# RMS-norm seams of the trunk: inverse root by Sqrt on ScalarE and reciprocal on VectorE, with an early table load and a reordered closing schedule

A Trainium2 kernel in raw Bass, reviewed for correctness before it was run.

## The reference

~~~python
import math
import jax
import jax.numpy as jnp
from jax import lax
import numpy as np
D_MODEL = 1024
BATCH = 1
SEQ = 128
DEPTH = 2
DEC_BATCH = 1
DEC_SEQ = 1024
PAST_LEN = 128
GRID_W = 64
N_EVEN = (DEPTH + 1) // 2
N_ODD = DEPTH // 2
ATT_WIDTH = D_MODEL // 2
POOL_WIDTH = D_MODEL - ATT_WIDTH
ATT_HEADS = 4
ATT_DH = ATT_WIDTH // (2 * ATT_HEADS)
ATT_DV = 2 * ATT_DH
Q_BLOCK = 128
ROPE_BASE = 10000.0
POOL_WINDOWS = (2, 4, 8, 16)
POOL_GROUP = POOL_WIDTH // len(POOL_WINDOWS)
GLA_HEADS = 4
GLA_DK_TOTAL = D_MODEL // 2
GLA_DV_TOTAL = D_MODEL
GLA_DK = GLA_DK_TOTAL // GLA_HEADS
GLA_DV = GLA_DV_TOTAL // GLA_HEADS
GATE_RANK = 16
GATE_TEMP = 16.0
CHUNK = 64
ODD_IN = 2 * GLA_DK_TOTAL + 2 * GLA_DV_TOTAL + 2 * GATE_RANK
FFN_HIDDEN = ((8 * D_MODEL + 3 * 256 - 1) // (3 * 256)) * 256
EPS = 1e-6
kernel_name = "hybrid_diffattn_pool_gla_prefix_dit_step"
F32 = jnp.float32
def rmsnorm(x, g):
    xf = x.astype(F32)
    y = xf * lax.rsqrt(jnp.mean(xf * xf, axis=-1, keepdims=True) + EPS)
    return (y * g.astype(F32)).astype(x.dtype)
def adaln(cvec, w, b):
    mod = jax.nn.silu(cvec) @ w + b
    return jnp.split(mod, 6, axis=-1)
def modulate(h, shift, scale):
    return h * (1 + scale) + shift
def axial_rope(x, rows, cols):
    half = ATT_DH // 2
    inv = 1.0 / (ROPE_BASE ** (jnp.arange(0, half, 2, dtype=F32) / half))
    def rot(xh, pos):
        ang = pos[:, None] * inv[None, :]
        ang = jnp.concatenate([ang, ang], axis=-1)
        cos = jnp.cos(ang)[None, :, None, None, :].astype(x.dtype)
        sin = jnp.sin(ang)[None, :, None, None, :].astype(x.dtype)
        x1, x2 = jnp.split(xh, 2, axis=-1)
        return xh * cos + jnp.concatenate([-x2, x1], axis=-1) * sin
    return jnp.concatenate([rot(x[..., :half], rows), rot(x[..., half:], cols)], axis=-1)
def diff_lambda(lam_p, layer):
    lp = lam_p.astype(F32)
    lam_init = 0.8 - 0.6 * math.exp(-0.3 * layer)
    lam = jnp.exp(jnp.sum(lp[0] * lp[1])) - jnp.exp(jnp.sum(lp[2] * lp[3])) + lam_init
    return lam, lam_init
def diff_attention(q, k, v, lam):
    B, Tq = q.shape[0], q.shape[1]
    nb = Tq // Q_BLOCK
    qb = q.reshape(B, nb, Q_BLOCK, ATT_HEADS, 2, ATT_DH).transpose(1, 0, 2, 3, 4, 5)
    scale = ATT_DH ** -0.5
    def one_block(qblk):
        s = jnp.einsum('bqhad,bkhad->bhaqk', qblk, k).astype(F32) * scale
        p = jax.nn.softmax(s, axis=-1)
        a = p[:, :, 0] - lam * p[:, :, 1]
        return jnp.einsum('bhqk,bkhv->bqhv', a.astype(v.dtype), v)
    o = lax.map(one_block, qb)
    return o.transpose(1, 0, 2, 3, 4).reshape(B, Tq, ATT_HEADS, ATT_DV)
def multiscale_pool(u, w_pool, pool_scale):
    B, T, C = u.shape
    cs = jnp.concatenate([jnp.zeros((B, 1, C), F32), jnp.cumsum(u.astype(F32), axis=1)], axis=1)
    t = jnp.arange(T)
    outs = []
    for g, w in enumerate(POOL_WINDOWS):
        lo = jnp.clip(t - w // 2, 0, T)
        hi = jnp.clip(t - w // 2 + w, 0, T)
        csg = cs[..., g * POOL_GROUP:(g + 1) * POOL_GROUP]
        cnt = (hi - lo).astype(F32)[None, :, None]
        ug = u[..., g * POOL_GROUP:(g + 1) * POOL_GROUP].astype(F32)
        y = (csg[:, hi] - csg[:, lo]) / cnt - ug
        outs.append(jnp.einsum('btc,cd->btd', y.astype(u.dtype), w_pool[g]))
    return jnp.concatenate(outs, axis=-1) * pool_scale
def even_project(h, w_in):
    B, T, _ = h.shape
    q, k, v, u = jnp.split(h @ w_in, [ATT_WIDTH, 2 * ATT_WIDTH, 3 * ATT_WIDTH], axis=-1)
    q = q.reshape(B, T, ATT_HEADS, 2, ATT_DH)
    k = k.reshape(B, T, ATT_HEADS, 2, ATT_DH)
    v = v.reshape(B, T, ATT_HEADS, ATT_DV)
    return q, k, v, u
def even_output(o, u, lam_init, subln_g, w_pool, pool_scale, w_out):
    B, T = o.shape[0], o.shape[1]
    o = rmsnorm(o, subln_g.reshape(ATT_HEADS, ATT_DV)) * (1.0 - lam_init)
    p = multiscale_pool(u, w_pool, pool_scale)
    return jnp.concatenate([o.reshape(B, T, ATT_WIDTH).astype(p.dtype), p], axis=-1) @ w_out
def gla_chunked(q, k, v, g, s0):
    B, T = q.shape[0], q.shape[1]
    N = T // CHUNK
    def r(a):
        return a.reshape(B, N, CHUNK, GLA_HEADS, a.shape[-1])
    q, k, v, g = r(q), r(k), r(v), r(g)
    b = jnp.cumsum(g, axis=2)
    b_last = b[:, :, -1]
    q_t = q * jnp.exp(b)
    k_t = k * jnp.exp(-b)
    k_end = k * jnp.exp(b_last[:, :, None] - b)
    mask = jnp.tril(jnp.ones((CHUNK, CHUNK), dtype=bool))
    A = jnp.where(mask, jnp.einsum('bnihd,bnjhd->bnhij', q_t, k_t), 0.0)
    o_intra = jnp.einsum('bnhij,bnjhv->bnihv', A, v)
    kv_chunk = jnp.einsum('bnjhd,bnjhv->bnhdv', k_end, v)
    def step(S, xs):
        qc, decay, kv = xs
        o = jnp.einsum('bihd,bhdv->bihv', qc, S)
        return S * decay[..., None] + kv, o
    S, o_inter = lax.scan(step, s0, (q_t.transpose(1, 0, 2, 3, 4),
                                     jnp.exp(b_last).transpose(1, 0, 2, 3),
                                     kv_chunk.transpose(1, 0, 2, 3, 4)))
    o = o_intra + o_inter.transpose(1, 0, 2, 3, 4)
    return o.reshape(B, T, GLA_HEADS, GLA_DV), S
def gla_project(h, w_in, w_gate_up, b_gate):
    B, T, _ = h.shape
    q, k, v, r, gd = jnp.split(h @ w_in, [GLA_DK_TOTAL, 2 * GLA_DK_TOTAL,
                                         2 * GLA_DK_TOTAL + GLA_DV_TOTAL,
                                         2 * GLA_DK_TOTAL + 2 * GLA_DV_TOTAL], axis=-1)
    q = q.reshape(B, T, GLA_HEADS, GLA_DK).astype(F32) * (GLA_DK ** -0.5)
    k = k.reshape(B, T, GLA_HEADS, GLA_DK).astype(F32)
    v = v.reshape(B, T, GLA_HEADS, GLA_DV).astype(F32)
    gates = []
    for d in range(2):
        logit = gd[..., d * GATE_RANK:(d + 1) * GATE_RANK] @ w_gate_up[d] + b_gate[d]
        gates.append((jax.nn.log_sigmoid(logit.astype(F32)) / GATE_TEMP).reshape(B, T, GLA_HEADS, GLA_DK))
    return q, k, v, r, gates
def gla_bidir(q, k, v, gates, s_f0, s_b0):
    o_f, s_f = gla_chunked(q, k, v, gates[0], s_f0)
    fl = lambda a: jnp.flip(a, axis=1)
    o_b, s_b = gla_chunked(fl(q), fl(k), fl(v), fl(gates[1]), s_b0)
    return o_f + fl(o_b), jnp.stack([s_f, s_b], axis=1)
def gla_output(o, r, norm_g, w_out):
    B, T = o.shape[0], o.shape[1]
    o = rmsnorm(o, norm_g.reshape(GLA_HEADS, GLA_DV)).reshape(B, T, GLA_DV_TOTAL).astype(r.dtype)
    return (o * jax.nn.silu(r)) @ w_out
def swiglu(h, w_in, w_out):
    a, b = jnp.split(h @ w_in, 2, axis=-1)
    return (jax.nn.silu(a) * b) @ w_out
def setup_inputs(seed: int = 0) -> dict:
    key = jax.random.key(seed)
    ks = jax.random.split(key, 32)
    def nrm(k, shape, scale):
        return jax.random.normal(k, shape, F32) * scale
    D = D_MODEL
    return {
        "x_prompt": nrm(ks[0], (BATCH, SEQ, D), 1.0),
        "x_sample": nrm(ks[1], (DEC_BATCH, DEC_SEQ, D), 1.0),
        "c": nrm(ks[2], (DEC_BATCH, D), 1.0),
        "cache_attn_k": nrm(ks[3], (DEC_BATCH, N_EVEN, PAST_LEN, ATT_HEADS, 2, ATT_DH), 1.0),
        "cache_attn_v": nrm(ks[4], (DEC_BATCH, N_EVEN, PAST_LEN, ATT_HEADS, ATT_DV), 1.0),
        "state_gla": nrm(ks[5], (DEC_BATCH, N_ODD, 2, GLA_HEADS, GLA_DK, GLA_DV), 0.5),
        "c_ctx": nrm(ks[6], (D,), 1.0),
        "norm1_g": 1.0 + nrm(ks[7], (DEPTH, D), 0.05),
        "norm2_g": 1.0 + nrm(ks[8], (DEPTH, D), 0.05),
        "w_mod": nrm(ks[9], (DEPTH, D, 6 * D), 0.5 * D ** -0.5),
        "b_mod": nrm(ks[10], (DEPTH, 6 * D), 0.02),
        "w_in_even": nrm(ks[11], (N_EVEN, D, 3 * ATT_WIDTH + POOL_WIDTH), D ** -0.5),
        "lam_params": nrm(ks[12], (N_EVEN, 4, ATT_DH), 0.1),
        "subln_g": 1.0 + nrm(ks[13], (N_EVEN, ATT_WIDTH), 0.05),
        "w_pool": nrm(ks[14], (N_EVEN, len(POOL_WINDOWS), POOL_GROUP, POOL_GROUP), POOL_GROUP ** -0.5),
        "pool_scale": 1.0 + nrm(ks[15], (N_EVEN, POOL_WIDTH), 0.1),
        "w_out_even": nrm(ks[16], (N_EVEN, D, D), D ** -0.5),
        "w_in_odd": nrm(ks[17], (N_ODD, D, ODD_IN), D ** -0.5),
        "w_gate_up": nrm(ks[18], (N_ODD, 2, GATE_RANK, GLA_DK_TOTAL), GATE_RANK ** -0.5),
        "b_gate": nrm(ks[19], (N_ODD, 2, GLA_DK_TOTAL), 0.1),
        "gla_norm_g": 1.0 + nrm(ks[20], (N_ODD, GLA_DV_TOTAL), 0.05),
        "w_out_odd": nrm(ks[21], (N_ODD, GLA_DV_TOTAL, D), GLA_DV_TOTAL ** -0.5),
        "w_ffn_in": nrm(ks[22], (DEPTH, D, 2 * FFN_HIDDEN), D ** -0.5),
        "w_ffn_out": nrm(ks[23], (DEPTH, FFN_HIDDEN, D), FFN_HIDDEN ** -0.5),
        "final_g": 1.0 + nrm(ks[24], (D,), 0.05),
    }
def reference(x_prompt, x_sample, c, cache_attn_k, cache_attn_v, state_gla, c_ctx,
              norm1_g, norm2_g, w_mod, b_mod, w_in_even, lam_params, subln_g, w_pool,
              pool_scale, w_out_even, w_in_odd, w_gate_up, b_gate, gla_norm_g, w_out_odd,
              w_ffn_in, w_ffn_out, final_g):
    xp, xs = x_prompt, x_sample
    Bp = xp.shape[0]
    n_lat = xs.shape[1]
    n_rows = n_lat // GRID_W
    rows = jnp.repeat(jnp.arange(n_rows, dtype=F32), GRID_W)
    cols = jnp.tile(jnp.arange(GRID_W, dtype=F32), n_rows)
    ks_new, vs_new, ss_new = [], [], []
    for l in range(DEPTH):
        m_ctx = adaln(c_ctx, w_mod[l], b_mod[l])
        m_lat = [m[:, None, :] for m in adaln(c, w_mod[l], b_mod[l])]
        hp = modulate(rmsnorm(xp, norm1_g[l]), m_ctx[0], m_ctx[1])
        hs = modulate(rmsnorm(xs, norm1_g[l]), m_lat[0], m_lat[1])
        i = l // 2
        if l % 2 == 0:
            lam, lam_init = diff_lambda(lam_params[i], l)
            q, k, v, u = even_project(hp, w_in_even[i])
            o = diff_attention(q, k, v, lam)
            out_p = even_output(o, u, lam_init, subln_g[i], w_pool[i], pool_scale[i], w_out_even[i])
            ks_new.append(k)
            vs_new.append(v)
            q, k, v, u = even_project(hs, w_in_even[i])
            q = axial_rope(q, rows, cols)
            k = axial_rope(k, rows, cols)
            k_all = jnp.concatenate([k, cache_attn_k[:, i].astype(k.dtype)], axis=1)
            v_all = jnp.concatenate([v, cache_attn_v[:, i].astype(v.dtype)], axis=1)
            o = diff_attention(q, k_all, v_all, lam)
            out_s = even_output(o, u, lam_init, subln_g[i], w_pool[i], pool_scale[i], w_out_even[i])
        else:
            q, k, v, r, gates = gla_project(hp, w_in_odd[i], w_gate_up[i], b_gate[i])
            z0 = jnp.zeros((Bp, GLA_HEADS, GLA_DK, GLA_DV), F32)
            o, s_ctx = gla_bidir(q, k, v, gates, z0, z0)
            out_p = gla_output(o, r, gla_norm_g[i], w_out_odd[i])
            ss_new.append(s_ctx)
            q, k, v, r, gates = gla_project(hs, w_in_odd[i], w_gate_up[i], b_gate[i])
            st = state_gla[:, i].astype(F32)
            o, _ = gla_bidir(q, k, v, gates, st[:, 0], st[:, 1])
            out_s = gla_output(o, r, gla_norm_g[i], w_out_odd[i])
        xp = xp + m_ctx[2] * out_p
        xs = xs + m_lat[2] * out_s
        hp = modulate(rmsnorm(xp, norm2_g[l]), m_ctx[3], m_ctx[4])
        hs = modulate(rmsnorm(xs, norm2_g[l]), m_lat[3], m_lat[4])
        xp = xp + m_ctx[5] * swiglu(hp, w_ffn_in[l], w_ffn_out[l])
        xs = xs + m_lat[5] * swiglu(hs, w_ffn_in[l], w_ffn_out[l])
    y_prompt = rmsnorm(xp, final_g)
    y_sample = rmsnorm(xs, final_g)
    new_attn_k = jnp.stack(ks_new, axis=1)
    new_attn_v = jnp.stack(vs_new, axis=1)
    new_gla_state = jnp.stack(ss_new, axis=1)
    return (y_prompt, y_sample, new_attn_k, new_attn_v, new_gla_state)
_drawn_inputs = setup_inputs
def setup_inputs(seed=0):
    import zlib
    import numpy as np
    out = dict(_drawn_inputs(seed))
    spreads = {}
    factors = {'cache_attn_k': 5.096,
     'cache_attn_v': 4.338,
     'state_gla': 8.0,
     'lam_params': 3.79,
     'subln_g': 3.496,
     'pool_scale': 2.696,
     'gla_norm_g': 5.919,
     'norm2_g': 2.883}
    for name, (base, spread) in spreads.items():
        noise = np.random.default_rng([zlib.crc32(name.encode()), seed]).standard_normal(out[name].shape)
        drawn = base * np.exp(spread * noise) if base else spread * noise
        out[name] = jnp.asarray(drawn.astype(out[name].dtype))
    for name, factor in factors.items():
        out[name] = (out[name] * factor).astype(out[name].dtype)
    return out
~~~

## The kernel before

This version passed the check below.

Parts that the change does not touch are left out, as marked.

~~~python
from contextlib import ExitStack
import concourse.bass as bass
from concourse import mybir
F32 = mybir.dt.float32
F32R = mybir.dt.float32r
U32 = mybir.dt.uint32
ALU = mybir.AluOpType
ACT = mybir.ActivationFunctionType
AX_X = mybir.AxisListType.X
P = 128
D = 1024
KT = D // P
CTX = 128
LAT = 1024
T = CTX + LAT
NC = 3
CW = T // NC
EPS = 1e-6
HEADS = 4
HIDDEN = 2816
FFN_PAIRS = HIDDEN // (2 * P)
LAM_INIT = 0.2
DH = 64
WINDOWS = (2, 4, 8, 16)
GCH = 64
NCHUNK = T // GCH
NT = T // P
GATE_TEMP = 16.0
DK_SCALE = float(P) ** -0.5
SHIFT1, SCALE1, GATE1, SHIFT2, SCALE2, GATE2 = range(6)
PAD = 8
PADW = PAD + CTX + 2 * PAD + LAT + PAD
EVEN_TILES = 16
U0, Q0, K0, V0 = 0, 4, 8, 12
MOD_FIRST = 2 * KT
ODD_TILES = 24
GLA_TILES = 8
# ... lines 38 to 43 left out
def build(nc, inp, out):
# ... lines 45 to 47 left out
    XB = 4 * KT * T
    C0 = 6656
    HH0, HL0, X0, W0 = C0, C0 + XB, C0 + 2 * XB, C0 + 3 * XB
    END = nc.sbuf_usable_end - base
# ... lines 52 to 87 left out
    O_OFF = [HH0 + 8 * T * h for h in range(HEADS)]
# ... lines 89 to 95 left out
    xs_dram = nc.dram_tensor("x_spill", [P, KT, T], F32, kind="Internal").ap()
    gla_dram = nc.dram_tensor("gla_spill", [GLA_TILES * HEADS, P, T], F32, kind="Internal").ap()
    nstage = [0]
    semaphores = []
    def stage():
# ... lines 101 to 103 left out
        psum = s.enter_context(nc.psum_tensor(f"ps{k}", [P, 8, 512], F32))
        def sem(name):
            semaphores.append(nc.alloc_semaphore(f"s{k}_{name}"))
# ... lines 107 to 164 left out
    def product(pe, acc, w_hi, w_lo, in_hi, in_lo, first, last, resumed=False):
        pe.matmul(acc, w_hi, in_hi, start=first, stop=False, skip_group_check=resumed)
        pe.matmul(acc, w_hi, in_lo, start=False, stop=False, skip_group_check=resumed)
        return pe.matmul(acc, w_lo, in_hi, start=False, stop=last, skip_group_check=resumed)
    class Seam:
        def __init__(self, sem, k, tag, offset, order, n, layer=None, shift=None, direct=0):
            self.order, self.n, self.layer, self.shift, self.direct = order, n, layer, shift, direct
            k = f"{k}_{tag}"
            sem = lambda name, sem=sem: sem(f"{tag}_{name}")
            self.stat = at(f"stat{k}", [P, NC, CW], F32, offset)
            self.sq = [at(f"sq{k}_{j}", [P, CW], F32, offset + 4 * CW * (NC + j)) for j in range(2)]
            self.squared, self.summed, self.averaged = sem("squared"), sem("summed"), sem("averaged")
            self.logged, self.rooted = sem("logged"), sem("rooted")
            self.scaled, self.high, self.low = sem("scaled"), sem("high"), sem("low")
            added = 0
            self.place, self.adds = {}, {}
            for e, (ft, c) in enumerate(order):
                if c in self.adds:
                    added += 1
                self.adds[c] = added
                self.place[ft, c] = (e, None if self.first(ft, c) else added - 1)
        def first(self, ft, c):
            return next(f for f, b in self.order if b == c) == ft
        def square(self, act, ft, c):
            e, a = self.place[ft, c]
            if a is not None and a >= 2:
                act.wait_ge(self.summed, a - 1)
            dst = self.stat[:, c] if a is None else self.sq[a % 2][:]
            act.activation(dst, x[:, ft, cs[c]], ACT.Square).then_inc(self.squared, 1)
        def total(self, pool, ft, c):
            e, a = self.place[ft, c]
            if a is None or (ft, c) in self.order[len(self.order) - self.direct:]:
                return
            pool.wait_ge(self.squared, e + 1)
            if a:
                pool.wait_ge(self.summed, a)
            pool.tensor_tensor(self.stat[:, c], self.stat[:, c], self.sq[a % 2][:], ALU.add).then_inc(self.summed, 1)
        def mean(self, pe, c, bank):
            direct = [v for v in self.order[len(self.order) - self.direct:] if v[1] == c]
            pe.wait_ge(self.summed, self.adds[c] - len(direct))
            mm = pe.matmul(bank, ones[:], self.stat[:, c], start=True, stop=not direct)
            for v in direct:
                e, a = self.place[v]
                pe.wait_ge(self.squared, e + 1)
                mm = pe.matmul(bank, ones[:], self.sq[a % 2][:], start=False, stop=v == direct[-1])
            mm.then_inc(self.averaged, 1)
        def root(self, act, c, bank):
            self.logarithm(act, c, bank)
            self.power(act, c)
        def logarithm(self, act, c, bank):
            act.wait_ge(self.averaged, c + 1)
            act.activation(self.stat[:, c], bank, ACT.Ln, bias=eps[:], scale=1.0 / D).then_inc(self.logged, 1)
        def power(self, act, c):
            act.wait_ge(self.logged, c + 1)
            act.activation(self.stat[:, c], self.stat[:, c], ACT.Exp, scale=-0.5).then_inc(self.rooted, 1)
        def scale(self, dve, c, kk):
            if kk == 0:
                dve.wait_ge(self.rooted, c + 1)
            for cols, v in pieces[c]:
                loc = slice(cols.start - c * CW, cols.stop - c * CW)
                last = dve.scalar_tensor_tensor(out=hl_f32[:, kk, cols], in0=x[:, kk, cols], scalar=amod[:, self.n, kk, v:v + 1],
                                                in1=self.stat[:, c, loc], op0=ALU.mult, op1=ALU.mult)
            last.then_inc(self.scaled, 1)
        def high_part(self, act, c, kk):
            act.wait_ge(self.scaled, KT * c + kk + 1)
            for cols, v in pieces[c]:
                last = act.activation(hh[:, kk, cols], hl_f32[:, kk, cols], ACT.Identity,
                                      bias=mod[:, self.layer, self.shift * KT + kk, v:v + 1])
            last.then_inc(self.high, 1)
        def low_part(self, dve, c, kk):
            dve.wait_ge(self.high, KT * c + kk + 1)
            for cols, v in pieces[c]:
                last = dve.scalar_tensor_tensor(out=hl[:, kk, cols], in0=hl_f32[:, kk, cols],
                                                scalar=mod[:, self.layer, self.shift * KT + kk, v:v + 1],
                                                in1=hh[:, kk, cols].bitcast(F32), op0=ALU.add, op1=ALU.subtract)
            last.then_inc(self.low, 1)
        def scale_final(self, dve, c, kk):
            if kk == 0:
                dve.wait_ge(self.rooted, c + 1)
            dve.scalar_tensor_tensor(out=hl_f32[:, kk, cs[c]], in0=x[:, kk, cs[c]], scalar=gnorm[:, self.n, kk:kk + 1],
                                     in1=self.stat[:, c], op0=ALU.mult, op1=ALU.mult).then_inc(self.scaled, 1)
        def through(self, dve, c, a, b):
            for kk in range(a, b):
                if kk < KT:
                    self.scale(dve, c, kk)
                if kk >= 2:
                    self.low_part(dve, c, kk - 2)
        def ready(self, pe, c, kk):
            pe.wait_ge(self.low, KT * c + kk + 1)
    class FirstGlaHead:
        def __init__(self):
            TB = 4 * T
# ... lines 257 to 268 left out
        def exps(self, act):
            act.wait_ge(self.sums_in, 16)
            for d in range(2):
                act.activation(self.k_t[:, d], self.q_t[:, d], ACT.Exp, scale=-1.0 / GATE_TEMP).then_inc(self.shrunk, 1)
            for d in range(2):
                ends = self.q_t[:, d].rearrange("p (n c) -> p n c", c=GCH)
                act.activation(self.decay[:, d].unsqueeze(2), ends[:, :, GCH - 1:GCH] if d == 0 else ends[:, :, 0:1], ACT.Exp,
                               scale=1.0 / GATE_TEMP).then_inc(self.decayed, 1)
            act.wait_ge(self.shrunk, 2)
            act.wait_ge(self.decayed, 2)
            for d in range(2):
                act.activation(self.q_t[:, d], self.q_t[:, d], ACT.Exp, scale=1.0 / GATE_TEMP).then_inc(self.grown, 1)
        def keys(self, pool):
            pool.wait_ge(self.qk_in, 16)
# ... lines 283 to 290 left out
    class OddProjection:
        TILES = 6
        PAIRS = 3 * HEADS
        NB = 4
        QK, V, R = range(3)
        GROUPS = [range(2 * g, min(2 * g + 2, NT)) for g in range((NT + 1) // 2)]
        COPIES = 2 * NC + (NT + 1) // 2
        PARTS = 4 * NC + (NT + 1) // 2
        def __init__(self, sem, k, ps, w_dram, ffn):
            self.ps, self.w_dram, self.ffn, self.norm = ps, w_dram, ffn, None
            WB = 4 * D
# ... lines 302 to 424 left out
        def scalar(self, act):
            def z_out_of_psum(h, c):
# ... lines 427 to 432 left out
                for d in range(2):
                    act.activation(self.z[:, d, cs[c]], self.ps[:, 6 + d, 0:CW], ACT.Identity,
                                   bias=bgate[:, d, h:h + 1]).then_inc(self.z_out, 1)
            def softplus(h):
                n = 3 * h
                act.wait_ge(self.z_out, 2 * NC * (h + 1))
                act.activation(self.soft[:], self.z[:], ACT.Abs).then_inc(self.soft_step, 1)
                act.wait_ge(self.soft_step, n + 1)
                act.activation(self.soft[:], self.soft[:], ACT.Exp, scale=-1.0).then_inc(self.soft_step, 1)
                act.wait_ge(self.soft_step, n + 2)
                act.activation(self.soft[:], self.soft[:], ACT.Ln, bias=ones[:, 0:1]).then_inc(self.soft_step, 1)
            def silu_of(p, j):
                h = p // 3
# ... lines 446 to 480 left out
        def tensor(self, pe, mean_bank):
# ... lines 482 to 487 left out
                    else:
                        mm = product(pe, self.ps[:, NC * (m % 2) + c, 0:CW], self.whi[:, m % self.NB, kk], self.wlo[:, m % self.NB, kk],
                                     hh[:, kk, cs[c]], hl[:, kk, cs[c]], kk == 0, kk == KT - 1)
                mm.then_inc(self.extra_mm if m < 0 else self.used_part, 1)
            def first_pair():
                pe.wait_ge(self.extra_low_done, 1)
                pe.wait_ge(self.ffn["added"], self.ffn["before_last"] + NC * KT)
                for c in range(NC):
                    if c == 2:
                        pe.wait_ge(self.extra_out, 1)
                    block(-1, c)
                    if c == 0:
                        pe.wait_ge(self.norm.logged, 2)
                    for m in range(2):
                        if c == 0 and m == 1:
                            self.norm.mean(pe, 2, mean_bank)
                        pe.wait_ge(self.w_low, m + 1)
                        if c == 2 and m == 1:
                            pe.wait_ge(self.norm.logged, 3)
                        block(m, c)
            def by_feature(p):
                h, kind = divmod(p, 3)
                for j in range(2):
                    m = 2 * p + j
                    pe.wait_ge(self.w_low, m + 1)
                    for c in range(NC):
                        b = NC * j + c
                        if kind == self.QK:
                            pe.wait_ge(self.silu_out, 2 * NC * (h - 1) + b + 1)
                        else:
                            pe.wait_ge(self.copied, self.COPIES * h + 2 * NC + min(b + 1, len(self.GROUPS)))
# ... lines 519 to 609 left out
    class OutWeights:
        place = (0, 1, 2, 1, 2, 0, 1, 2)
        tile_ahead = {3: 1, 4: 2, 5: 0, 6: 3, 7: 4}
        def __init__(self, name, w_dram, raw_off, first_off, over_raw_in=False):
            self.over_raw_in = over_raw_in
            def sem(what):
                semaphores.append(nc.alloc_semaphore(f"{name}_{what}"))
                return semaphores[-1]
            WB = 4 * D
# ... lines 619 to 639 left out
    class LastHead:
# ... lines 641 to 647 left out
        def begin(self, sem, ps):
            self.ps = ps
            self.inverted, self.scale_step, self.normed = sem("inverted"), sem("scale_step"), sem("normed")
            self.turned, self.o_high, self.o_low = sem("turned"), sem("o_high"), sem("o_low")
        def bank(self, b):
            return self.ps[:, 6 + b % 2, 0:P * len(self.blocks[b])]
        def cols(self, b):
# ... lines 655 to 666 left out
        def normalise(self, dve):
            dve.reciprocal(self.rinv, self.esum).then_inc(self.inverted, 1)
            dve.wait_ge(self.scale_step, 5)
            dve.tensor_tensor(self.o_tok[:], self.o_tok[:], self.oscale.unsqueeze(2).broadcast_to([P, NT, P]),
# ... lines 671 to 679 left out
        def high(self, act, b):
            act.wait_ge(self.turned, b + 1)
            act.activation(o_hi[HEADS - 1][:, self.cols(b)], self.bank(b), ACT.Copy,
                           scale=subg[:, HEADS - 1:HEADS]).then_inc(self.o_high, 1)
        def low(self, dve, b):
            dve.wait_ge(self.o_high, b + 1)
# ... lines 686 to 698 left out
    class LastGlaHead:
# ... lines 700 to 714 left out
        def scales(self, pool):
            pool.tensor_scalar(self.rstd, self.ss, DK_SCALE * DK_SCALE / (2 * P), EPS, ALU.mult, ALU.add).then_inc(self.rooted, 1)
            pool.wait_ge(self.rooted, 1)
            pool.tensor_tensor(self.rstd, self.rstd, self.half, ALU.pow).then_inc(self.rooted, 1)
            pool.wait_ge(self.rooted, 2)
            pool.tensor_scalar(self.rstd, self.rstd, DK_SCALE, None, ALU.mult).then_inc(self.rooted, 1)
        def turn(self, pe, b):
            j, blocks, cols, bank = self.part(b)
# ... lines 723 to 744 left out
        def vector(self, dve, mods):
            dve.wait_ge(self.rooted, 3)
            dve.tensor_tensor(self.o_tok[:], self.o_tok[:], self.rstd.unsqueeze(2).broadcast_to([P, NT, 2 * P]),
                              ALU.mult).then_inc(self.normed, 1)
# ... lines 749 to 756 left out
    def trunk(layer, weights, residual, in_hi, in_lo, first_mod, MODS, scales=(), odd=None, result=None, pending=None):
        s, sem, ps, k = stage()
        N = FFN_PAIRS
        LAST = KT - 2
        with s:
            WB = 4 * D
# ... lines 763 to 783 left out
            MOD_AHEAD = pending.mods_ahead if pending is not None else 0
# ... lines 785 to 794 left out
            for m in range(KT // 2):
                X, V = (4, 7) if m % 2 == 0 else (7, 4)
                items += [(0, m, X, m, 1), (1, m, 5, m + 4, 2), (2, m, X, m, 2), (3, m, 6, m, 1), ('v', 2 * m, V, 2 * m, 0),
                          (4, m, X, m + 4, 2), (5, m, 5, m, 2), ('v', 2 * m + 1, V, 2 * m + 1, 0), (6, m, X, m + 4, 1)]
            N_ITEMS = len(items)
            STEADY = (0, 0, 0, 0, 8, 7, 7, 7, 7, 0, 0, 0)
            CLOSING = (0, 0, 0, 8, 14, 14)
# ... lines 802 to 818 left out
            L = N - 1
            BL = N_ITEMS * L
# ... lines 821 to 895 left out
            def _(act):
# ... lines 897 to 919 left out
                def cast_sums(i):
                    wait(act, wsum, i, 4, 4)
                    act.activation(s_hi[:].rearrange("p s k n -> p (s k n)"), s_raw[:].rearrange("p s k n -> p (s k n)"),
                                   ACT.Copy).then_inc(wout_high, 1)
                def silu(i, n, t, c, bank):
                    wait(act, made, i, 12, bank[0] + 1)
                    if n == 0:
                        wait(act, fac_low, i, 9, 0)
                    act.activation(hid[:, t, c], ps[:, bank[0] % 4, 0:CW], ACT.Silu).then_inc(silu_done, 1)
                def factor_high(i, f):
                    if f in fac_sum:
# ... lines 931 to 1035 left out
                if odd is not None:
# ... lines 1037 to 1050 left out
                    for ft in range(4):
                        square_final(2, ft)
                    tail.root(act, 1, end_bank[1])
                    for ft in range(4, KT):
                        square_final(2, ft)
                    for kk in range(KT):
                        tail.high_part(act, 1, kk)
                        if kk == 4:
                            tail.root(act, 2, end_bank[2])
                    for kk in range(KT):
                        tail.high_part(act, 2, kk)
                    odd.scalar(act)
                    return
                plain_high(5)
                for ft in range(KT):
                    square_final(1, ft)
                for ft in range(6):
                    square_final(2, ft)
                tail.logarithm(act, 1, end_bank[1])
                for ft in range(6, KT):
                    square_final(2, ft)
                tail.power(act, 1)
                tail.root(act, 2, end_bank[2])
            @block.gpsimd
            def _(pool):
                def split_in(t):
                    pool.wait_ge(win_high, 2 * t + 2)
                    pool.tensor_tensor(wi_lo[:, t].rearrange("p a k n -> p (a k n)"), raw_in[:, t],
                                       wi_hi[:, t].rearrange("p a k n -> p (a k n)").bitcast(F32), ALU.subtract).then_inc(win_low, 2)
                def split_unit(i, t, ab):
                    wait(pool, win_high, i, 4, 2 * t + ab + 1)
                    pool.tensor_tensor(wi_lo[:, 0, ab].rearrange("p k n -> p (k n)"), raw_in[:, 0, ab * D:(ab + 1) * D],
                                       wi_hi[:, 0, ab].rearrange("p k n -> p (k n)").bitcast(F32), ALU.subtract).then_inc(win_low, 1)
                def split_out(i):
# ... lines 1085 to 1143 left out
            def _(pe):
# ... lines 1145 to 1235 left out
                    for c in range(NC):
                        tile(m, c)
                tile(LAST, 0)
                tile(LAST + 1, 0)
                tile(LAST, 1)
                pe.wait_ge(taken, place[LAST, 0] + 1)
                norm.mean(pe, 0, mean_bank[0])
                tile(LAST + 1, 1)
                tile(LAST, 2)
                tile(LAST + 1, 2)
                pe.wait_ge(taken, place[LAST + 1, 0] + 1)
                pe.wait_ge(win_low, 2)
                pe.wait_ge(norm.logged, 1)
                pe.wait_ge(taken, place[LAST, 1] + 1)
                first_block(0, 0, 0, first=True)
                norm.mean(pe, 1, mean_bank[1])
                first_block(0, 0, 1)
                pe.wait_ge(taken, place[LAST + 1, 2] + 1)
                norm.mean(pe, 2, mean_bank[2])
                pe.wait_ge(win_low, 4)
                pe.wait_ge(norm.logged, 2)
                pe.wait_ge(taken, place[LAST, 2] + 1)
                first_block(0, 1, 0)
                first_block(0, 1, 1)
                for c in (1, 2):
                    for t in range(2):
                        pe.wait_ge(hid_done, 2 * c + t - 1)
                        first_block(c, t, 0, first=t == 0)
                        first_block(c, t, 1)
                body(1)
                with pe.Fori(2, L) as i:
                    body(i)
                for n, beside in enumerate(portions(CLOSING)):
                    hidden(L, n, beside)
                for n in range(6, 9):
                    hidden(L, n, order=last_blocks)
                contract(0)
                hidden(L, 9, order=last_blocks)
                tail.mean(pe, 0, end_bank[0])
                for n in (10, 11):
                    hidden(L, n, order=last_blocks)
                pe.wait_ge(tail.logged, 1)
                contract(1)
                contract(2, range(0, 6))
                pe.wait_ge(silu_done, 6 * N)
                tail.mean(pe, 1, end_bank[1])
                contract(2, range(6, KT))
                if odd is not None:
                    odd.tensor(pe, end_bank[2])
                else:
                    tail.mean(pe, 2, end_bank[2])
            @block.vector
            def _(dve):
                def evict(m, c):
# ... lines 1290 to 1297 left out
                def gate(i, n, t, c, block):
                    wait(dve, silu_done, i, 6, n + 1)
                    wait(dve, made, i, 12, block + 1)
                    dve.tensor_tensor(hid[:, t, c], ps[:, block % 4, 0:CW], hid[:, t, c], ALU.mult).then_inc(hid_done, 1)
                def add_into(ft, c, bank):
                    for cols, v in pieces[c]:
                        loc = slice(cols.start - c * CW, cols.stop - c * CW)
# ... lines 1305 to 1309 left out
                def add(i, e):
# ... lines 1311 to 1314 left out
                    add_into(ft, c, bank)
                def plain_add(c, fts=range(KT)):
                    for ft in fts:
                        dve.wait_ge(out_acc, BL + KT * c + ft + 1)
# ... lines 1319 to 1411 left out
                plain_low(3)
                plain_add(0)
                gate(L, 4, 1, 1, 9)
                plain_low(4)
                if odd is not None:
                    tail.through(dve, 0, 0, 4)
                    gate(L, 5, 1, 2, 11)
                    tail.through(dve, 0, 4, 7)
                    plain_low(5)
                    tail.through(dve, 0, 7, 8)
                    plain_add(1, range(0, 3))
                    tail.through(dve, 0, 8, 9)
                    plain_add(1, range(3, 6))
                    tail.through(dve, 0, 9, KT + 2)
                    plain_add(1, range(6, KT))
                    plain_add(2)
                    odd.vector(dve)
                    return
                for kk in range(4):
                    tail.scale_final(dve, 0, kk)
                gate(L, 5, 1, 2, 11)
                plain_low(5)
                plain_add(1, range(0, 4))
                for kk in range(4, KT):
                    tail.scale_final(dve, 0, kk)
                    plain_add(1, range(kk, kk + 1))
                plain_add(2)
                for c in (1, 2):
                    for kk in range(KT):
                        tail.scale_final(dve, c, kk)
    def attention(qkvu, w_off, weights):
        s, sem, ps, k = stage()
        KALL = T + CTX
        UN = NT
        UNITS = HEADS * UN
        KB = NT
        with s:
            set0 = P0_OFF
# ... lines 1450 to 1508 left out
            BLOCKS = (range(0, 4), range(4, 8), range(8, 9))
# ... lines 1510 to 1546 left out
            def _(dve):
# ... lines 1548 to 1562 left out
                def combine(n):
                    h, u, r = n // UN, n % UN, n % 2
                    w = CTX if u == 0 else T
                    dve.wait_ge(exped, 2 * n + 2)
                    dve.reciprocal(rs1[:, r:r + 1], esum[:, h % 2, 1, u:u + 1]).then_inc(weighed, 1)
                    dve.wait_ge(weighed, 2 * n + 1)
                    dve.scalar_tensor_tensor(out=w1[:, r:r + 1], in0=rs1[:, r:r + 1], scalar=esum[:, h % 2, 0, u:u + 1],
# ... lines 1570 to 1611 left out
                for n in range(UNITS + 2):
# ... lines 1613 to 1619 left out
                    if u == 2 and h >= 1:
                        dve.reciprocal(rinv[:, (h - 1) % 2], esum[:, (h - 1) % 2, 0]).then_inc(inverted, 1)
                    if n in side:
                        side_out_of_psum(n)
# ... lines 1624 to 1631 left out
            def _(act):
# ... lines 1633 to 1642 left out
                def square(n):
# ... lines 1644 to 1646 left out
                    if u == 0 and h >= 2:
                        act.wait_ge(final_step, 5 * (h - 1))
                    act.activation(junk[:], o_tok[h][:, u], ACT.Square, accum_out=ss[:, h % 2, u:u + 1]).then_inc(squared, 1)
                def exps(n):
                    h, u, r = n // UN, n % UN, n % 2
# ... lines 1652 to 1703 left out
            def _(pool):
# ... lines 1705 to 1713 left out
                def scales(h):
                    r, n = h % 2, 5 * h
                    pool.wait_ge(squared, UN * (h + 1))
                    pool.wait_ge(inverted, h + 1)
                    pool.tensor_tensor(oscale[:, r], ss[:, r], rinv[:, r], ALU.mult).then_inc(final_step, 1)
# ... lines 1719 to 1833 left out
    def opening(w_dram, result, w_off):
        s, sem, ps, k = stage()
        PAIRS = EVEN_TILES // 2
        GROUPS = KT // 2
        GW = 4 * P
        with s:
            WB = 4 * D
# ... lines 1841 to 1849 left out
            win = [at(f"win{k}_{j}", [P, PADW], F32, o + j * 4 * PADW) for j in range(3)]
            stat = at(f"stat{k}", [P, T], F32, o)
            even = at(f"even{k}", [P, T], F32, o + 4 * T)
            odd = [stat, at(f"odd{k}", [P, T], F32, o + 8 * T)]
            o += 12 * PADW
            mods = ModulationBeside(sem, k, ps, o, o + 16 * D, MOD_FIRST, 36, (1,))
            mod_tiles = lambda p: range(36)[4 * p + max(0, min(p, 7) - 3):4 * p + 4 + max(0, min(p + 1, 7) - 3)]
            o = QK0 + 8 * 4 * T
            wm = [at(f"wm{k}_{b}", [P, 4, KT, P], F32, o + b * 4 * WB) for b in range(2)]
            rows = at(f"rows{k}", [P, GW], F32, o + 8 * WB)
            silu_pad = at(f"silu_pad{k}", [P, KT, 32], F32, o + 8 * WB + 4 * GW)
            pick = at(f"pick{k}", [P, 2], F32, o + 8 * WB + 4 * GW + 128 * KT)
            assert 8 * WB + 4 * GW + 128 * KT + 32 <= 32 * T
            assert 12 * T <= 12 * PADW
            cond_in, consts_in, x_in = sem("cond_in"), sem("consts_in"), [sem(f"x_in{g}") for g in range(GROUPS)]
            wm_in = [sem(f"wm_in{b}") for b in range(2)]
            cleared, silu_done, picked = sem("cleared"), sem("silu_done"), sem("picked")
            rows_done, rows_out, mod_done, modulated = sem("rows_done"), sem("rows_out"), sem("mod_done"), sem("modulated")
            squared, summed, averaged, logged, rooted = (sem("squared"), sem("summed"), sem("averaged"), sem("logged"),
                                                         sem("rooted"))
            scaled, high, low = sem("scaled"), sem("high"), sem("low")
            own_squared = sem("own_squared")
            lam_step, lam_exp = sem("lam_step"), sem("lam_exp")
            w_in = [sem(f"w_in{j}") for j in range(2)]
            w_high, w_low, multiplied, taken, pool_step = (sem("w_high"), sem("w_low"), sem("multiplied"), sem("taken"),
                                                           sem("pool_step"))
            small = [(ident, "c_ident"), (bmod, "b_mod"), (gnorm, "gnorm"), (lamp, "lam"), (rot_t, "c_rot"),
                     (mask_gla, "c_mask"), (subg, "subln"), (pscale, "pscale"), (edge, "c_edge"), (bgate, "bgate"),
                     (vnorm, "gla_norm")]
            kinds = lambda ap: ap.rearrange("p (a m) v -> p a m v", a=2)
            tile_place = lambda name, m: at(f"{name}{k}", [P, LAT], F32, QK0 + m * 4 * T)
# ... lines 1881 to 1933 left out
            def _(act):
# ... lines 1935 to 1952 left out
                for g in range(GROUPS):
                    act.wait_ge(x_in[g], 16)
                    if g:
                        act.wait_ge(summed, g)
                    act.activation(even[:], x[:, 2 * g], ACT.Square).then_inc(squared, 1)
                act.wait_ge(cleared, 3)
                act.activation(silu_c[:, 0, 0:1], ones[:, 0:1], ACT.Ln)
                act.wait_ge(averaged, GROUPS)
                act.activation(stat[:].rearrange("p (b n) -> p b n", b=NC), ps[:, 0:NC, 0:CW], ACT.Ln, bias=eps[:],
                               scale=1.0 / D).then_inc(logged, 1)
                act.wait_ge(logged, 1)
                act.activation(stat[:], stat[:], ACT.Exp, scale=-0.5).then_inc(rooted, 1)
                for kk in range(KT):
                    act.wait_ge(scaled, kk + 1)
# ... lines 1967 to 1971 left out
                act.wait_ge(lam_step, 2)
                act.activation(lamw[:, 2:4], lamw[:, 0:2], ACT.Exp).then_inc(lam_exp, 1)
                mods.silu(act)
                for p in range(PAIRS):
# ... lines 1976 to 1980 left out
            def _(pool):
                pool.memset(silu_pad[:], 0.0).then_inc(cleared, 1)
                pool.memset(ones[:], 1.0).then_inc(cleared, 1)
                pool.memset(eps[:], EPS).then_inc(cleared, 1)
                def split(m):
                    pool.wait_ge(w_high, m + 1)
# ... lines 1987 to 2028 left out
            def _(pe):
# ... lines 2030 to 2049 left out
                def first_pair(kk):
                    if kk == 0:
                        pe.wait_ge(logged, 1)
                        pe.wait_ge(w_low, 2)
                    pe.wait_ge(low, kk + 1)
# ... lines 2055 to 2061 left out
                for g in range(GROUPS):
                    pe.wait_ge(summed, g + 1)
                    for c in range(NC):
                        mm = pe.matmul(ps[:, c, 0:CW], ones[:], odd[g % 2][:, cs[c]], start=g == 0, stop=g == GROUPS - 1)
                    mm.then_inc(averaged, 1)
                for g in range(2):
                    modulation_rows(g)
# ... lines 2069 to 2087 left out
            def _(dve):
                def total(g):
                    dve.wait_ge(x_in[g], 16)
                    if g >= 2:
                        dve.wait_ge(averaged, g - 1)
                    dve.tensor_tensor(odd[g % 2][:], x[:, 2 * g + 1], x[:, 2 * g + 1], ALU.mult).then_inc(own_squared, 1)
                    dve.wait_ge(squared, g + 1)
                    dve.wait_ge(own_squared, g + 1)
                    dve.tensor_tensor(odd[g % 2][:], odd[g % 2][:], even[:], ALU.add).then_inc(summed, 1)
                def modulation_of(g):
                    dve.wait_ge(mod_done, g + 1)
# ... lines 2099 to 2114 left out
                def rows_out_of_psum(g):
# ... lines 2116 to 2118 left out
                    dve.tensor_copy(rows[:], ps[:, 6, 0:GW]).then_inc(rows_out, 1)
                def scale(kk):
                    for cols, v in ((slice(0, CTX), 0), (slice(CTX, T), 1)):
                        last = dve.scalar_tensor_tensor(out=hl_f32[:, kk, cols], in0=x[:, kk, cols], scalar=amod[:, 0, kk, v:v + 1],
# ... lines 2123 to 2154 left out
                for g in range(GROUPS):
                    if g == 0:
                        dve.wait_ge(rooted, 1)
                    scale(2 * g)
                    if g == 0:
# ... lines 2160 to 2184 left out
    def gla(weights, first_head):
        s, sem, ps, k = stage()
        TB = 4 * T
        OC = 2 * P
        NPAIR = NCHUNK // 2
        KVS = 2 * NPAIR
        with s:
# ... lines 2192 to 2222 left out
            KV_BANKS = ((0, 1), (2, 3))
            pair_order = [list(range(NPAIR)), [0] + list(range(NPAIR - 1, 0, -1))]
            chunk_of = lambda ap: ap.rearrange("p (n c) -> p n c", c=GCH)
            BLOCKS = (range(0, 4), range(4, 8), range(8, 9))
            ROUNDS = 2 * len(BLOCKS)
# ... lines 2228 to 2243 left out
            STEPS = count
# ... lines 2245 to 2320 left out
            def _(act):
                def exps(h):
                    act.wait_ge(sums_in, 16 * h)
                    need(act, k_end_turned, ROUNDS * h)
                    for d in range(2):
                        act.activation(k_t[:, d], sums[:, d], ACT.Exp, scale=-1.0 / GATE_TEMP).then_inc(shrunk, 1)
                    for d in range(2):
                        last = chunk_of(sums[:, d])[:, :, GCH - 1:GCH] if d == 0 else chunk_of(sums[:, d])[:, :, 0:1]
                        need(act, stepped, STEPS * (h - 1))
                        act.activation(decay[h % 2][:, d].unsqueeze(2), last, ACT.Exp, scale=1.0 / GATE_TEMP).then_inc(decayed, 1)
                    need(act, o_done, NT * (h - 1))
                    for d in range(2):
                        act.activation(q_t[h % 2][:, d], sums[:, d], ACT.Exp, scale=1.0 / GATE_TEMP).then_inc(grown, 1)
                def begin(h):
                    act.wait_ge(start_in, 16 * (h + 1))
# ... lines 2336 to 2346 left out
                def out_of_psum(h, t):
# ... lines 2348 to 2350 left out
                    if h >= 2:
                        act.wait_ge(o_turned, ROUNDS * (h - 1))
                        act.wait_ge(rooted, 4 * (h - 1))
                    act.activation(dst, src, ACT.Square, accum_out=ss[h % 2][:, t:t + 1]).then_inc(squared, 1)
                    act.wait_ge(squared, n + 1)
                    act.activation(dst, src, ACT.Copy).then_inc(o_out, 1)
                def normalise(h):
                    act.wait_ge(rooted, 4 * h + 4)
                    act.wait_ge(o_out, NT * (h + 1))
                    for t in range(NT):
                        act.activation(o_tok[h % 2][:, t], o_tok[h % 2][:, t], ACT.Copy, scale=rstd[:, t:t + 1]).then_inc(normed, 1)
                def split_high(h, j):
                    act.wait_ge(finished, ROUNDS * h + len(BLOCKS) * (j + 1))
# ... lines 2364 to 2384 left out
            def _(pool):
# ... lines 2386 to 2389 left out
                def keys_at_end(h, d):
                    pool.wait_ge(a_done, ROUNDS * h + len(BLOCKS) * (d + 1))
                    need(pool, decayed, 2 * h)
                    pool.tensor_tensor(chunk_of(k_t[:, d]), chunk_of(k_t[:, d]),
                                       decay[h % 2][:, d].unsqueeze(2).broadcast_to([P, NCHUNK, GCH]),
                                       ALU.mult).then_inc(k_end_ready, 1)
                def root(h):
                    n = 4 * h
                    pool.wait_ge(squared, NT * (h + 1))
                    need(pool, normed, NT * h)
                    pool.tensor_scalar(rstd[:], ss[h % 2][:], DK_SCALE * DK_SCALE / OC, EPS, ALU.mult, ALU.add).then_inc(rooted, 1)
                    pool.wait_ge(rooted, n + 1)
                    pool.tensor_tensor(rstd[:], rstd[:], half[:], ALU.pow).then_inc(rooted, 1)
                    pool.wait_ge(rooted, n + 2)
                    pool.tensor_scalar(rstd[:], rstd[:], DK_SCALE, None, ALU.mult).then_inc(rooted, 2)
                def split_low(h, j):
                    pool.wait_ge(high, 2 * h + j + 1)
# ... lines 2407 to 2566 left out
    WQ = X0 + 4 * EVEN_TILES * T
# ... lines 2568 to 2654 left out
_OUTS = {"y": (P, KT, T), "new_k": (HEADS, P, CTX), "new_v": (HEADS, P, CTX), "new_state": (2, HEADS, P, 2 * P)}
def kernel(**inputs):
# ... lines 2657 to 2661 left out
    for name, v in layout({n: _np.asarray(v) for n, v in inputs.items()}).items():
        arrays[f"in_{name}_dram"] = v
        inp[name] = nc.dram_tensor(f"in_{name}_dram", v.shape, F32, kind="ExternalInput").ap()
    for name, shape in _OUTS.items():
        out[name] = nc.dram_tensor(f"out_{name}_dram", shape, F32, kind="ExternalOutput").ap()
# ... lines 2667 to 2674 left out
~~~

## The change

Each `Seam` used to form rstd on ScalarE as exp(-0.5·ln(mean + eps)). The new version takes `ACT.Sqrt` straight from the PSUM mean and lets VectorE invert the result in place, just before the first scaling of that column block. A one-element `warm` activation ahead of the wait brings the Sqrt table in early, so the load overlaps the wait for the mean. The last trunk's VectorE order is rearranged so that most of the final scaling of block 0 is done before the last gate.

~~~diff
--- before.py
+++ after.py
@@ -173,9 +173,9 @@
             sem = lambda name, sem=sem: sem(f"{tag}_{name}")
             self.stat = at(f"stat{k}", [P, NC, CW], F32, offset)
             self.sq = [at(f"sq{k}_{j}", [P, CW], F32, offset + 4 * CW * (NC + j)) for j in range(2)]
             self.squared, self.summed, self.averaged = sem("squared"), sem("summed"), sem("averaged")
-            self.logged, self.rooted = sem("logged"), sem("rooted")
+            self.rooting, self.rooted = sem("rooting"), sem("rooted")
             self.scaled, self.high, self.low = sem("scaled"), sem("high"), sem("low")
             added = 0
             self.place, self.adds = {}, {}
             for e, (ft, c) in enumerate(order):
@@ -208,19 +208,22 @@
                 pe.wait_ge(self.squared, e + 1)
                 mm = pe.matmul(bank, ones[:], self.sq[a % 2][:], start=False, stop=v == direct[-1])
             mm.then_inc(self.averaged, 1)
         def root(self, act, c, bank):
-            self.logarithm(act, c, bank)
-            self.power(act, c)
-        def logarithm(self, act, c, bank):
+            self.warm(act)
+            self.square_root(act, c, bank)
+        def square_root(self, act, c, bank):
             act.wait_ge(self.averaged, c + 1)
-            act.activation(self.stat[:, c], bank, ACT.Ln, bias=eps[:], scale=1.0 / D).then_inc(self.logged, 1)
-        def power(self, act, c):
-            act.wait_ge(self.logged, c + 1)
-            act.activation(self.stat[:, c], self.stat[:, c], ACT.Exp, scale=-0.5).then_inc(self.rooted, 1)
+            act.activation(self.stat[:, c], bank, ACT.Sqrt, bias=eps[:], scale=1.0 / D).then_inc(self.rooting, 1)
+        def warm(self, act):
+            act.activation(silu_c[:, 0, 0:1], ones[:, 0:1], ACT.Sqrt)
+        def invert(self, dve, c):
+            dve.wait_ge(self.rooting, c + 1)
+            dve.reciprocal(self.stat[:, c], self.stat[:, c]).then_inc(self.rooted, 1)
+            dve.wait_ge(self.rooted, c + 1)
         def scale(self, dve, c, kk):
             if kk == 0:
-                dve.wait_ge(self.rooted, c + 1)
+                self.invert(dve, c)
             for cols, v in pieces[c]:
                 loc = slice(cols.start - c * CW, cols.stop - c * CW)
                 last = dve.scalar_tensor_tensor(out=hl_f32[:, kk, cols], in0=x[:, kk, cols], scalar=amod[:, self.n, kk, v:v + 1],
                                                 in1=self.stat[:, c, loc], op0=ALU.mult, op1=ALU.mult)
@@ -239,9 +242,9 @@
                                                 in1=hh[:, kk, cols].bitcast(F32), op0=ALU.add, op1=ALU.subtract)
             last.then_inc(self.low, 1)
         def scale_final(self, dve, c, kk):
             if kk == 0:
-                dve.wait_ge(self.rooted, c + 1)
+                self.invert(dve, c)
             dve.scalar_tensor_tensor(out=hl_f32[:, kk, cs[c]], in0=x[:, kk, cs[c]], scalar=gnorm[:, self.n, kk:kk + 1],
                                      in1=self.stat[:, c], op0=ALU.mult, op1=ALU.mult).then_inc(self.scaled, 1)
         def through(self, dve, c, a, b):
             for kk in range(a, b):
@@ -496,15 +499,15 @@
                     if c == 2:
                         pe.wait_ge(self.extra_out, 1)
                     block(-1, c)
                     if c == 0:
-                        pe.wait_ge(self.norm.logged, 2)
+                        pe.wait_ge(self.norm.rooting, 2)
                     for m in range(2):
                         if c == 0 and m == 1:
                             self.norm.mean(pe, 2, mean_bank)
                         pe.wait_ge(self.w_low, m + 1)
                         if c == 2 and m == 1:
-                            pe.wait_ge(self.norm.logged, 3)
+                            pe.wait_ge(self.norm.rooting, 3)
                         block(m, c)
             def by_feature(p):
                 h, kind = divmod(p, 3)
                 for j in range(2):
@@ -1065,12 +1068,11 @@
                 for ft in range(KT):
                     square_final(1, ft)
                 for ft in range(6):
                     square_final(2, ft)
-                tail.logarithm(act, 1, end_bank[1])
+                tail.root(act, 1, end_bank[1])
                 for ft in range(6, KT):
                     square_final(2, ft)
-                tail.power(act, 1)
                 tail.root(act, 2, end_bank[2])
             @block.gpsimd
             def _(pool):
                 def split_in(t):
@@ -1244,17 +1246,17 @@
                 tile(LAST, 2)
                 tile(LAST + 1, 2)
                 pe.wait_ge(taken, place[LAST + 1, 0] + 1)
                 pe.wait_ge(win_low, 2)
-                pe.wait_ge(norm.logged, 1)
+                pe.wait_ge(norm.rooting, 1)
                 pe.wait_ge(taken, place[LAST, 1] + 1)
                 first_block(0, 0, 0, first=True)
                 norm.mean(pe, 1, mean_bank[1])
                 first_block(0, 0, 1)
                 pe.wait_ge(taken, place[LAST + 1, 2] + 1)
                 norm.mean(pe, 2, mean_bank[2])
                 pe.wait_ge(win_low, 4)
-                pe.wait_ge(norm.logged, 2)
+                pe.wait_ge(norm.rooting, 2)
                 pe.wait_ge(taken, place[LAST, 2] + 1)
                 first_block(0, 1, 0)
                 first_block(0, 1, 1)
                 for c in (1, 2):
@@ -1273,9 +1275,9 @@
                 hidden(L, 9, order=last_blocks)
                 tail.mean(pe, 0, end_bank[0])
                 for n in (10, 11):
                     hidden(L, n, order=last_blocks)
-                pe.wait_ge(tail.logged, 1)
+                pe.wait_ge(tail.rooting, 1)
                 contract(1)
                 contract(2, range(0, 6))
                 pe.wait_ge(silu_done, 6 * N)
                 tail.mean(pe, 1, end_bank[1])
@@ -1426,16 +1428,16 @@
                     plain_add(1, range(6, KT))
                     plain_add(2)
                     odd.vector(dve)
                     return
-                for kk in range(4):
+                for kk in range(6):
                     tail.scale_final(dve, 0, kk)
                 gate(L, 5, 1, 2, 11)
                 plain_low(5)
-                plain_add(1, range(0, 4))
-                for kk in range(4, KT):
-                    tail.scale_final(dve, 0, kk)
-                    plain_add(1, range(kk, kk + 1))
+                tail.scale_final(dve, 0, 6)
+                plain_add(1, range(0, 2))
+                tail.scale_final(dve, 0, 7)
+                plain_add(1, range(2, KT))
                 plain_add(2)
                 for c in (1, 2):
                     for kk in range(KT):
                         tail.scale_final(dve, c, kk)
@@ -1864,9 +1866,9 @@
             cond_in, consts_in, x_in = sem("cond_in"), sem("consts_in"), [sem(f"x_in{g}") for g in range(GROUPS)]
             wm_in = [sem(f"wm_in{b}") for b in range(2)]
             cleared, silu_done, picked = sem("cleared"), sem("silu_done"), sem("picked")
             rows_done, rows_out, mod_done, modulated = sem("rows_done"), sem("rows_out"), sem("mod_done"), sem("modulated")
-            squared, summed, averaged, logged, rooted = (sem("squared"), sem("summed"), sem("averaged"), sem("logged"),
+            squared, summed, averaged, logged, rooted = (sem("squared"), sem("summed"), sem("averaged"), sem("rooting"),
                                                          sem("rooted"))
             scaled, high, low = sem("scaled"), sem("high"), sem("low")
             own_squared = sem("own_squared")
             lam_step, lam_exp = sem("lam_step"), sem("lam_exp")
~~~

## The check

The check is the build for the chip, then a run in the instruction-level simulator with its race detector on. The run must end, and the outputs must be finite and agree with the reference within bounds. The ways it can end:

A. it passes
B. a data race: two accesses to the same memory (SBUF, PSUM or DRAM) that nothing orders, a PSUM bank conflict among them
C. a semaphore race: a wait that different increments can meet, or an increment or clear that is not ordered with a wait and can change what the wait sees
D. deadlock or hang: instructions wait on each other for ever, whether the build finds the cycle, the simulator stops, or the run times out
E. NaN or inf turns up in an output or on the way
F. wrong values: finite, but they differ from the reference by more than the check allows
G. a read of memory that was never written or still holds another tile's data, or an access out of bounds
H. the build refuses the kernel: no space, an operand or instruction that the hardware rules do not allow, or a check of the builder such as low-precision accumulation
I. the chip stops the program with an error

## The review, before the run

**Statistics buffer `stat[:, c]`.** The PE reads it in `mean`, and ScalarE overwrites it only after `wait_ge(self.averaged, c + 1)`. VectorE inverts it after `dve.wait_ge(self.rooting, c + 1)`. The scaling reads it after `dve.wait_ge(self.rooted, c + 1)`. The same-engine read-after-write is therefore covered. Safe.

**Counts.** `rooting` gets one increment per c from Sqrt. `rooted` gets one per c from the reciprocal, because `invert` runs only at `kk == 0` and c rises 0, 1, 2. Thresholds 1, 2 and 3 are reachable, and each semaphore has one producer engine. Safe.

**PSUM mean banks.** The PE's `norm.logged`/`tail.logged` waits become `rooting`. Sqrt is the only reader of the bank and carries that increment, so bank reuse is ordered as before. Safe.

**Closing VectorE order.** Six `scale_final` calls now precede `gate(L, 5, 1, 2, 11)`. They need `rooting >= 1`. Sqrt 0 needs `tail.mean(pe, 0, ...)`, which precedes `hidden(L, 10)`, so no cycle appears. The c = 0 columns of `hl` have been consumed by then, as before. The order of `scaled` increments is unchanged.

**Opening.** Only a semaphore's name changes; the variable `logged` keeps its meaning.

**Numerics.** 1/sqrt(mean + eps) is the same function with positive input. Sqrt and reciprocal are accurate enough, and no NaN path appears.

**Scratch target of `warm`.** This place deserves the least trust. `act.activation(silu_c[:, 0, 0:1], ones[:, 0:1], ACT.Sqrt)` has no wait and no increment, and every `root` call writes the same element.

The opening's similar Ln write happens once. It is followed by `act.wait_ge(logged, 1)` on a later ScalarE instruction before `mods.silu(act)`, so a semaphore orders it with the next ScalarE instructions.

In the odd tail, the `high_part(act, 1, kk)` calls between `root(1)` and `root(2)` wait on `scaled`. VectorE raises that only after `rooting` reached 2, so those two writes are ordered.

In the last trunk, ScalarE runs `tail.root(act, 1, ...)`, then `square_final(2, 6)` and `square_final(2, 7)`, then `tail.root(act, 2, ...)`. The waits in between were traced:
- `averaged >= 2` comes from the PE's `mean(1)`, which does not depend on the first warm.
- The squares wait for `plain_add(2)`, which VectorE issues before `scale_final(1, 0)`. It has not yet waited for `rooting >= 2`.
- The `summed` waits for `sq` reuse reach back to (2, 4) and (2, 5), squared before the first warm.
- `averaged >= 3` is waited for after the second warm.

No semaphore path therefore joins the two writes to `silu_c[:, 0, 0:1]`. Only ScalarE's program order does.

The existing code does not rely on that order. `FirstGlaHead.exps` waits for its own `shrunk` and `decayed` before overwriting `q_t`. The GLA `out_of_psum` waits for `squared` between Square and Copy into one `dst`. These costly waits suggest that the detector demands a semaphore for same-engine write-after-write and write-after-read. If it does, the second warm is reported.

**Lifetime of `silu_c`.** Whether the modulation matmuls read it is not shown. If they do and a later trunk does not recompute it, the context column would hold 1.0 in 128 features, giving wrong values. `silu` being a method of the modulation object suggests recomputation per stage, but the shown code does not settle it. PE reads in the first phase of a trunk should precede the last squares that ScalarE waits for, so a cross-engine conflict is less likely.

**Build.** Operands and dtypes match instructions already in use. A leftover `.logged` user in unseen code would fail, but the edits look complete.

Chances: A 0.37, B 0.42, C 0.02, D 0.03, E 0.01, F 0.11, G 0.01, H 0.03, I 0.00.

Forecast: B.

## The result

The version failed with a data race.

~~~text
RaceCondition: Single-core race (core 0)
WRITE(silu_c_54) without proper synchronization with prior op WRITE(silu_c_54) which is Activation instruction #1264, but this WRITE is only synchronized with Activation instructions through #1263.
Prior Instruction I-15305 : ACT Activation out=[dt.float32@silu_c_54_set:[[16, 128], [1, 1]]] in=[dt.float32@ones_50_set:[[128, 128], [1, 1]], 0, 1, 0] func=ActivationFunctionType.Sqrt 
Current Instruction I-15314 : ACT Activation out=[dt.float32@silu_c_54_set:[[16, 128], [1, 1]]] in=[dt.float32@ones_50_set:[[128, 128], [1, 1]], 0, 1, 0] func=ActivationFunctionType.Sqrt 
~~~

## The repair

A later version passed the same check. Against the failing version:

~~~diff
--- before.py
+++ after.py
@@ -203,25 +203,25 @@
             direct = [v for v in self.order[len(self.order) - self.direct:] if v[1] == c]
             pe.wait_ge(self.summed, self.adds[c] - len(direct))
             mm = pe.matmul(bank, ones[:], self.stat[:, c], start=True, stop=not direct)
             for v in direct:
                 e, a = self.place[v]
                 pe.wait_ge(self.squared, e + 1)
                 mm = pe.matmul(bank, ones[:], self.sq[a % 2][:], start=False, stop=v == direct[-1])
             mm.then_inc(self.averaged, 1)
         def root(self, act, c, bank):
-            self.warm(act)
+            self.warm(act, 3 * (self.n - 1) + c)
             self.square_root(act, c, bank)
         def square_root(self, act, c, bank):
             act.wait_ge(self.averaged, c + 1)
             act.activation(self.stat[:, c], bank, ACT.Sqrt, bias=eps[:], scale=1.0 / D).then_inc(self.rooting, 1)
-        def warm(self, act):
-            act.activation(silu_c[:, 0, 0:1], ones[:, 0:1], ACT.Sqrt)
+        def warm(self, act, j):
+            act.activation(silu_c[:, j // 2, j % 2:j % 2 + 1], ones[:, 0:1], ACT.Sqrt)
         def invert(self, dve, c):
             dve.wait_ge(self.rooting, c + 1)
             dve.reciprocal(self.stat[:, c], self.stat[:, c]).then_inc(self.rooted, 1)
             dve.wait_ge(self.rooted, c + 1)
         def scale(self, dve, c, kk):
             if kk == 0:
                 self.invert(dve, c)
             for cols, v in pieces[c]:
                 loc = slice(cols.start - c * CW, cols.stop - c * CW)
~~~

## Why

**The fault.** The change adds a dummy activation that brings the Sqrt table in early:

`act.activation(silu_c[:, 0, 0:1], ones[:, 0:1], ACT.Sqrt)`

It has no `then_inc`, so no semaphore can report its completion directly. `root` calls `warm` every time, so every call writes the same column of `silu_c`. The tool names two such writes: the same output, the same input `ones`, and `func=ActivationFunctionType.Sqrt` in both.

**Which pair.** The message prints no source line. The closing code of the last trunk on ScalarE fits it closely:

1. `square_final(2, ft)` for ft 0 to 5.
2. `tail.root(act, 1, end_bank[1])`: warm, wait for `averaged`, Sqrt.
3. `square_final(2, ft)` for ft 6 and 7.
4. `tail.root(act, 2, end_bank[2])`: its warm comes before its wait.

The first warm directly follows the square of block 2, tile 5. If `order` runs through block 2 in this sequence, the square of tile 7 has some add number a. It executes `act.wait_ge(self.summed, a - 1)`. That covers the add of tile 5, because tile 7 reuses the `sq` half that tile 5 used. The add itself followed `pool.wait_ge(self.squared, e + 1)` for tile 5.

ScalarE therefore knows its own work to be complete through the square of tile 5, the instruction just before the warm. This is the shape of the message: the prior write is #1264 and the synchronisation reaches #1263.

The Sqrt in step 2 does increment `rooting`, and its completion would cover the warm. In the lines shown, nothing ScalarE waits for before step 4 depends on that increment. VectorE waits for `rooting` 2 only in `scale_final(dve, 1, 0)`, after `plain_add(2)`. The next ScalarE wait, for `averaged` 3, stands behind the second warm.

The identifiers I-15305 and I-15314 are nine apart. That fits steps 2 and 3 if each wait takes an identifier and each `square_final` emits two waits and a square. The body of `square_final` is among the lines left out, so this is only consistent.

The other pair of `root` calls that is shown is ordered. In the odd tail, `tail.high_part(act, 1, kk)` runs between `root` 1 and `root` 2. It waits for `scaled` to reach 9 or more, which VectorE brings about only after `rooting` 2.

**The repair.** Both changed places are one cure. `root` passes `3 * (self.n - 1) + c`, and `warm` writes `silu_c[:, j // 2, j % 2:j % 2 + 1]`. Two calls with different seam number or block then touch different elements, so there is no overlap left to order. If the four seams carry n = 1 to 4, which the left-out constructors would show, j runs from 0 to 11. The last element is then `silu_c[:, 5, 1:2]`, inside the 16-element row seen in the message.

The repair adds no synchronisation; it removes the shared address. That is a true cure of the conflict and not a suppression of the check. With n = 1, j = 0 still meets the element of the opening's Ln write. The repaired version passed, so that reuse is ordered.

The Sqrt, the reciprocal, the `rooting` waits and the new VectorE order stay as they were. The repaired version passed with all of them, so none of them is a fault in itself.

**Not settled.** The exact source pair is inferred. The lines that call `norm.root` are left out and cannot be excluded by code.

## On a chip

Harm on a chip is unlikely: both instructions are identical and write the square root of 1.0 to the same scratch element, so either order leaves the same value. This rests on the code and on the operands in the message; no chip run is shown.

## The review in hindsight

The forecast was right and the cause was named. The deciding step was to trace the waits between two warms of the last trunk, down to "The `summed` waits for `sq` reuse reach back to (2, 4) and (2, 5), squared before the first warm." The tool's limit of #1263, one instruction before the prior write, is what that step predicts. The review also cleared the odd tail by the `scaled` waits, which narrowed the place.

That the detector counts same-engine write-after-write was inferred from existing waits such as the one between Square and Copy in `out_of_psum`. The run confirmed it.

The second suspicion, that overwriting `silu_c` spoils the modulation values, was not borne out. The repaired version writes more elements of `silu_c` and passed.

## What to carry to other kernels

A dummy instruction that only warms a table still writes memory, and the race detector does not order two such ScalarE writes by program order: they need a wait or an explicit drain between them. When such a write moves into a helper that is called repeatedly, look for a wait between consecutive calls that depends on the completion of the earlier write or of a later compute instruction on that engine, or for an explicit drain. If there is none, give each call its own scratch element, as the repair did, and check who else reads or writes that element. A wait placed after the second write does not help it.
